# A change to a kernel

A Trainium2 kernel in raw Bass. Each change is traced through the code before it is run; then its result is given, and at the end why.

## The inputs

From the reference program:

~~~python
D_MODEL = 1024
BATCH = 1
SEQ = 256
DEPTH = 2
DEC_BATCH = 8
DEC_SEQ = 4
PAST_LEN = 1024
PAGE_SIZE = 128
N_EVEN = (DEPTH + 1) // 2
N_ODD = DEPTH // 2
H_A = 8
D_A = 64
Q_BLOCK = 128
MIX_A = H_A * D_A
H_B = 4
DK_B = 128
DV_B = 128
CONV_W = 4
DELTA_CHUNK = 64
CONV_DIM = H_B * (2 * DK_B + DV_B)
MIX_B = H_B * DV_B
MIX_EVEN = MIX_A + MIX_B
EVEN_WIDTHS = (MIX_A, MIX_A, MIX_A, H_A, CONV_DIM, H_B, H_B, MIX_B)
EVEN_PROJ = MIX_A * 3 + H_A + CONV_DIM + 2 * H_B + MIX_B
D_C = 2 * D_MODEL
H_C = 8
GD_C = D_C // H_C
CHUNK_C = 128
N_GROUPS = 4
EXPERTS_PER_GROUP = 8
N_EXPERTS = N_GROUPS * EXPERTS_PER_GROUP
TOP_K_INNER = 2
D_EXPERT = 256
EPS = 1e-6
kernel_name = 'fox_deltanet_gmlp_hmoe_step'
~~~

The reference program's inputs, by name, type and shape:

~~~text
x_prompt: float32 [1, 256, 1024]
x_sample: float32 [8, 4, 1024]
cache_k: float32 [1, 80, 128, 8, 64]
cache_v: float32 [1, 80, 128, 8, 64]
cache_logf: float32 [1, 80, 128, 8]
state_delta: float32 [1, 8, 4, 128, 128]
state_conv: float32 [1, 8, 3, 1536]
page_table: int32 [8, 8]
norm_mix: float32 [2, 1024]
norm_ffn: float32 [2, 1024]
norm_final: float32 [1024]
w_in_even: float32 [1, 1024, 3600]
w_out_even: float32 [1, 1024, 1024]
fox_forget_bias: float32 [1, 8]
dn_conv_w: float32 [1, 4, 1536]
dn_a_log: float32 [1, 4]
dn_dt_bias: float32 [1, 4]
dn_norm_w: float32 [1, 128]
w_in_odd: float32 [1, 1024, 4096]
gm_ln_w: float32 [1, 2048]
gm_ln_b: float32 [1, 2048]
gm_spatial_w: float32 [1, 8, 128, 128]
gm_spatial_b: float32 [1, 8, 128]
w_out_odd: float32 [1, 2048, 1024]
moe_router_group: float32 [2, 1024, 4]
moe_router_expert: float32 [2, 1024, 32]
moe_w_gate: float32 [2, 32, 1024, 256]
moe_w_up: float32 [2, 32, 1024, 256]
moe_w_down: float32 [2, 32, 256, 1024]
~~~

## The kernel

This version passes the check below. Parts that the changes do not touch are left out, as marked.

~~~python
from contextlib import ExitStack
import concourse.bass as bass
from concourse import mybir
F32 = mybir.dt.float32
I32 = mybir.dt.int32
ALU = mybir.AluOpType
ACT = mybir.ActivationFunctionType
AX = mybir.AxisListType
P = 128
D = 1024
KD = D // P
TP, NB, QS = 256, 8, 4
TS = NB * QS
T = TP + TS
# ... lines 15 to 17 left out
NPAIR = HA // 2
NPAGE, PG = 8, 128
HB, DB = 4, 128
CW = 4
NCT = 12
XC = (CW - 1) + TP + NB * (CW - 1 + QS)
XS = CW - 1 + TP
# ... lines 25 to 35 left out
ROUNDS = (TP + TS) // EC
# ... lines 37 to 47 left out
SEMS = """x_loaded small_loaded rest_loaded pagetab_loaded ss_done rms_done h_ready hT_ps hT_dve hT_act
 first_ps fz_copied   fz_ln
 proj_ps proj_done w_used kv_ps kv_copied    cs27 cst_done cw_done
  conv_raw conv_done
# ... lines 52 to 58 stand in the diff
 p_rdy p_chain pw_rdy spb_ps spb_act spb_dve g_ps xgd xga gu_ps silu act t_ps at_ev dn_ps y_ev o_ps xadd
 hot_ps hot_act hot_dve
 rr_done  out_misc dve_chain act_chain pool_chain """.split()
class Named(dict):
    __getattr__ = dict.__getitem__
def build(nc, t):
    ctx = ExitStack()
    with ctx:
        def sb(name, shape, dt=F32):
            return ctx.enter_context(nc.sbuf_tensor(name, shape, dt))
# ... lines 69 to 72 left out
        ps = ctx.enter_context(nc.psum_tensor("ps", [P, 8, 512], F32))
        x = sb("x", [P, 3, D])
        htok = sb("htok", [P, 3, D])
        hT = sb("hT", [P, KD, T])
        arena = sb("arena", [P, RSLOTS * UNIT + 5240])
        ring = arena[:, 0:RSLOTS * UNIT].rearrange("p (s n) -> p s n", s=RSLOTS)
        work = arena[:, SLOTS * UNIT:]
        vquad = ring[:, 0:SLOTS, :].rearrange("p (q b) (j c) -> p q b j c", b=4, j=4)
        cum = sb("cum", [P, 2 * P])
        ident = sb("ident", [P, P])
# ... lines 83 to 89 stand in the diff
        esr = sb("esr", [P, NE])
        osel = sb("osel", [P, 15])
        rev = sb("rev", [P, NE])
        nw = sb("nw", [P, 5, KD])
        sm = sb("sm", [P, 520])
        wsm = sb("wsm", [P, KD, 16])
        wr = sb("wr", [P, 2, KD, NG + NE])
        ptab = sb("ptab", [1, NB * NPAGE], I32)
        flag = sb("flag", [1, 4], I32)
        lfp = sb("lfp", [P, 2, NPAGE, 32])
        cs27 = sb("cs27", [P, NCT, 27])
        cst = sb("cst", [P, NCT * P])
# ... lines 102 to 108 stand in the diff
        biasrow, alog, expa, fz = col(46, 16), col(62, 4), col(66, 4), col(70, 48)
        fz3 = fz.rearrange("p (t c) -> p t c", t=3)
        fa = col(118, 48)
        fb = col(166, 48)
# ... lines 113 to 118 left out
        kdc = col(310, 12).rearrange("p (t h) -> p t h", t=3)
# ... lines 120 to 128 left out
        def wk(off, *dims):
            n = 1
            for d in dims:
                n *= d
            a = work[:, off:off + n]
            if len(dims) == 2:
                return a.rearrange("p (a b) -> p a b", a=dims[0])
            if len(dims) == 3:
                return a.rearrange("p (a b c) -> p a b c", a=dims[0], b=dims[1])
            return a
        qkT = wk(0, 8, T)
        xc = wk(2304, NCT, XC)
        cv = wk(6084, NCT, T)
        gT = wk(9540, HB, T)
        A = 10692
        qz = wk(A, NB * NPAIR, HA * QS)
        kbuf = [wk(o, 4, 512) for o in (A + 1024, A + 3072, 2304, A + 7168)]
        kpT = wk(A + 5120, 4, NPAIR, P)
        dsq = wk(A + 7168, 8, T)
        rec = wk(A + 9472, T)
        sS = wk(A + 9472, 1056)
        sO = sS[:, 0:512]
        sPT = wk(A + 10528, 9, P)
        lfx, acx = wk(A + 9472, NPAGE, P), wk(A + 10528, NPAGE, P)
        acc = wk(A + 11680, 2, NPAGE * 32)
        pP = wk(A + 11424, 2, 384)
        pPT = wk(A + 12192, 2, 384)
        vT = wk(A + 11424, 4, T)
        craw = wk(A + 7168, NCT, XC)
        scin = wk(A + 10948, NCT * P)
        cwr = wk(A + 12484, P)
        ktok = htok[:, :, 0:512]
        vtok = htok[:, :, 512:1024]
        mixT = hT
        S0 = wk(0, NB * HB, P)
        dU = wk(A, 3, HB, P)
# ... lines 165 to 171 stand in the diff
        eR = wk(A + 9216, 3, HB, P)
        oT = wk(A + 10752, HB, T)
        Sp = wk(A + 11904, 2, HB, P)
        kdt = htok[:, :, 0:512].rearrange("p t (h e) -> p t h e", h=HB)
        vdt = htok[:, :, 512:1024].rearrange("p t (h e) -> p t h e", h=HB)
# ... lines 177 to 185 stand in the diff
        lnw = wk(12288, DC)
        lnb = wk(14336, DC)
        wmT = wk(16384, HC, P)
        wsn = wk(17408, HC, P)
        wrep = wk(17408, HC * QS)
        wS = wk(17440, HC, TS)
        rep = wk(17696, NB, QS)
# ... lines 193 to 308 left out
        def inv_no(l, i):
            return 3 * min(l, 2) + 2 * max(l - 2, 0) + i + 1
# ... lines 311 to 319 left out
        def _(sp):
            for i, (r0, n) in enumerate(TOK):
                src = t["x_prompt"][0, r0:r0 + n, :] if i < 2 else t["x_sample"].rearrange("b q d -> (b q) d")
                sp.dma_start(x[0:n, i, :], src).then_inc(s.x_loaded, 16)
# ... lines 324 to 332 left out
            for dst, src in small:
                sp.dma_start(dst, src).then_inc(s.small_loaded, 16)
            def load(sl, src):
                sp.dma_start(ring[:, sl, :].rearrange("p (a b) -> p a b", a=src.shape[1]) if len(src.shape) == 3
                             else ring[:, sl, :], src).then_inc(s_w[sl], 16)
# ... lines 338 to 405 left out
            for dst, src in rest:
                sp.dma_start(dst, src).then_inc(s.rest_loaded, 16)
# ... lines 408 to 433 left out
            sp.dma_start(S0[:, :, :], t["state_delta"][0].rearrange("b h k v -> k (b h) v")).then_inc(s.s0_loaded, 16)
# ... lines 435 to 470 left out
            for j, i in enumerate(ROWS_FIRST):
                r0, m = TOK[i]
                sp.wait_ge(s.h_ready, rows_no(4) + j + 1)
                dst = t["y_prompt"][0, r0:r0 + m, :] if i < 2 else t["y_sample"].rearrange("b q d -> (b q) d")
                sp.dma_start(dst, htok[0:m, i, :]).then_inc(s.out_misc, 16)
# ... lines 476 to 478 left out
        def _(pool):
            nonlocal consts_made, ident_made
            n = [0]
            def ch(ins):
                n[0] += 1
                ins.then_inc(s.pool_chain, 1)
                pool.wait_ge(s.pool_chain, n[0])
            def sel(ap, pattern, base, cm, fill=0.0, op=ALU.is_ge):
                ch(nc.gpsimd.affine_select(out=ap, in_=ap, compare_op=op, fill=fill, base=base,
                                           pattern=pattern, channel_multiplier=cm))
            pool.dma_start(ptab[:, :], t["page_table"].rearrange("(o b) n -> o (b n)", o=1)).then_inc(s.pagetab_loaded, 16)
            ch(nc.gpsimd.memset(ident[:, :], 0.0))
            sel(ident[:, :], [[-1, P]], 0, 1, 1.0, ALU.not_equal)
            ident_made = n[0]
            ch(nc.gpsimd.memset(cum[:, :], 1.0))
            sel(ut, [[1, P]], 0, -1)
# ... lines 495 to 497 left out
            sel(negq[:, :], [[-1, P]], 0, 1, -BIG)
            ch(nc.gpsimd.memset(negT[:, :], 0.0))
            sel(negT[:, :], [[1, P]], 0, -1, -BIG)
            ch(nc.gpsimd.memset(lvl[:, :, :], 0.0))
            for l in range(7):
                b = 1 << l
                v = lvl[:, l, :].rearrange("p (n two b) -> p n two b", two=2, b=b)[:, :, 1, :]
                ch(nc.gpsimd.memset(v, 1.0))
                sel(v, [[-2 * b, P // (2 * b)], [0, b]], 0, 1)
                sel(v, [[2 * b, P // (2 * b)], [0, b]], b - 1, -1)
# ... lines 508 to 522 stand in the diff
                ch(nc.gpsimd.iota(pcode[EC * j:EC * (j + 1), :], pattern=[[QE * ECODE, NQ]], base=ECODE * j,
                                  channel_multiplier=1, allow_small_or_imprecise_dtypes=True))
            ch(nc.gpsimd.iota(turn_of[:, :], pattern=[[-QE * ECODE, NQ]], base=0, channel_multiplier=0,
                              allow_small_or_imprecise_dtypes=True))
# ... lines 527 to 554 left out
                                       cvp[bass.ds(page, 1)].rearrange("a (p j) h d -> (a p) (j h d)", j=4))\
                            .then_inc(s_v[qd], 16)
            for grp in range(2):
                for qd in range(2):
# ... lines 559 to 564 stand in the diff
            tr = nc.tensor.transpose
            def hT_copied(n, k):
                pe.wait_ge((s.hT_dve, s.hT_act)[k % 2], 4 * n + k // 2 + 1)
            def transpose_k(n, k):
                if k >= 4:
                    hT_copied(n, k - 4)
                for i, (r0, m) in enumerate(TOK):
                    last = tr(ps[:, k % 4, r0:r0 + m], x[0:m, i, k::KD], ident[0:m, 0:m])
                last.then_inc(s.hT_ps, 1)
            def transpose_tile(src, j, late=()):
                for k in range(KD):
                    for jj in range(j + 1) if j == 2 and k in late else (j,):
# ... lines 577 to 580 left out
                        last = tr(ps[:, k, r0:r0 + m], src[0:m, i, k::KD], ident[0:m, 0:m])
                    if j == 2:
                        last.then_inc(s.hT_ps, 1)
            def spin(bank, n):
                for _ in range(n):
                    mm(ps[:, bank, 0:2 * P], ident[:, :], cum[:, 0:2 * P], start=True, stop=True)
            def out_proj(j, c):
# ... lines 588 to 595 left out
                for qr in range(4):
                    last = mm(ps[TS * qr:TS * (qr + 1), 4, 0:QC], mixT[:, 2 * j + c, TP:T],
# ... lines 598 to 602 left out
            for _ in range(20):
                mm(ps[:, 0, 0:P], ident[:, :], ident[:, :], start=True, stop=True)
# ... lines 605 to 607 left out
            def small():
# ... lines 609 to 615 left out
                tr(ps[:, 6, 0:48], cwr[0:48, :], ident[0:48, 0:48]).then_inc(s.first_ps, 1)
                for c in range(NCT):
                    last = tr(ps[:, 5, 24 * c:24 * (c + 1)], scin[0:24, P * c:P * (c + 1)], ident[0:24, 0:24])
                last.then_inc(s.first_ps, 1)
            for c in range(28):
# ... lines 621 to 640 left out
                if c >= 25:
# ... lines 642 to 644 left out
                    for j in range(3 * (c - 25), min(3 * (c - 25) + 3, 8)):
                        if j >= 3:
                            pe.wait_ge(s.dl_qk, j - 2)
                        mm(ps[:, 5 + j % 3, 0:T], bc(ident[0:8, j:j + 1], [8, P]), rec[0:8, :], start=True,
                           stop=True).then_inc(s.dl_ss_ps, 1)
            pe.wait_ge(s.proj_done, 28)
            for j in range(6):
# ... lines 652 to 654 left out
                for c in range(4):
                    src = qkT[:, 4 + c, r0:r0 + m] if j % 2 == 0 else vT[:, c, r0:r0 + m]
# ... lines 657 to 666 left out
            def pa_scores(h):
# ... lines 668 to 672 left out
                for qb, c0, nk in ((0, 0, P), (1, P, TP)):
# ... lines 674 to 680 left out
                    last = mm(b[:, c0 + nk - P:c0 + nk], ident[:, :], negq[:, :], start=False, stop=True,
                              skip_group_check=True)
# ... lines 683 to 690 left out
            def pa_out(h):
# ... lines 692 to 698 left out
                mm(b[:, 0:TP], vtok[:, 0, P * pr:P * (pr + 1)], pPT[:, h % 2, 0:TP], start=True, stop=False,
                   skip_group_check=True)
                mm(b[:, P:TP], vtok[:, 1, P * pr:P * (pr + 1)], pPT[:, h % 2, TP:384], start=False, stop=True,
                   skip_group_check=True).then_inc(s.pa_o_ps, 1)
# ... lines 703 to 734 left out
            for grp in range(2):
# ... lines 736 to 738 left out
                for pg in range(NPAGE):
# ... lines 740 to 742 left out
                    if pg:
                        mm(b, acx[:, pg - 1, :], one.rearrange("p (j a) -> p j a", j=4), start=False, stop=False,
                           skip_group_check=True)
                mm(ps[:, 2, 0:TS], acx[:, NPAGE - 1, :], one[:, 0:TS], start=True, stop=False,
                   skip_group_check=True)
# ... lines 748 to 763 left out
                for j in range(9):
                    if j % 4 == 0:
                        pe.wait_ge(s.sa_exp, 3 * grp + j // 4 + 1)
                    if j == 8:
                        last = tr(ps[0:TS, 7, 0:P], sS[:, 1024:1056], ident[:, :])
                    else:
                        last = tr(ps[:, 5 + j // 4, P * (j % 4):P * (j % 4 + 1)], sS[:, P * j:P * (j + 1)], ident[:, :])
                last.then_inc(s.sa_pt_ps, 1)
                pe.wait_ge(s.sa_pt, grp + 1)
                for qd in range(2):
                    pe.wait_ge(s_v[qd], 256 * (grp + 1))
                    for j in range(4):
                        for bl in range(4):
                            mm(ps[32 * bl:32 * bl + 32, 7, :], sPT[:, 4 * qd + j, 32 * bl:32 * bl + 32],
                               vquad[:, qd, bl, j], start=qd == 0 and j == 0, stop=False, skip_group_check=True)\
                                .then_inc(s.vpage_free, 1)
                for bl in range(4):
                    last = mm(ps[32 * bl:32 * bl + 32, 7, :], sPT[0:TS, 8, 32 * bl:32 * bl + 32], vtok[0:TS, 2, :],
                              start=False, stop=True, skip_group_check=True)
                last.then_inc(s.sa_o_ps, 1)
                pe.wait_ge(s.sa_o, 3 * grp + 1)
                for c in range(NPAIR):
                    last = tr(ps[:, 5, P * c:P * (c + 1)], sO[:, P * c:P * (c + 1)], ident[:, :])
# ... lines 787 to 789 left out
            for j in range(6):
# ... lines 791 to 793 left out
                for c in range(4):
                    last = tr(ps[0:m, j % 3, P * c:P * (c + 1)], cv[:, (4 if j % 2 == 0 else 8) + c, r0:r0 + m],
                              ident[:, :])
# ... lines 797 to 811 left out
            for i, (r0, m) in enumerate(TOK):
                if i:
                    pe.wait_ge(s.dl_kk, 2 * i)
                for w in range(2):
                    for h in range(HB):
                        last = mm(ps[0:m, w, P * h:P * h + m], cv[:, 4 + h, r0:r0 + m],
                                  cv[:, (4 if w == 0 else 0) + h, r0:r0 + m], start=True, stop=True)
                last.then_inc(s.dl_kk_ps, 1)
            pe.wait_ge(s.dl_kk, 6)
            pe.wait_ge(s.dl_eR, 3)
            pe.wait_ge(s.dl_dt, 12)
            for l in range(7):
                for i in inv_tiles(l):
                    pe.wait_ge(s.dl_mt, inv_no(l, i))
                    pe.wait_ge(s.dl_t, 1 + (2 * inv_no(l - 1, i) if l else 0))
# ... lines 827 to 830 left out
                    last.then_inc(s.dl_u_ps, 1)
                for i in inv_tiles(l):
                    m = TOK[i][1]
                    pe.wait_ge(s.dl_u, inv_no(l, i))
# ... lines 835 to 840 left out
                    last.then_inc(s.dl_t_ps, 1)
            pe.wait_ge(s.dl_scaled, 2)
            pe.wait_ge(s.dl_t, 3 + 2 * inv_no(5, 1))
            for i, (r0, m) in enumerate(TOK):
# ... lines 845 to 847 left out
                    last = mm(ps[:, 2 * i + 1, P * h:P * h + m], kbe[0:m, i, h, :], dTT[0:m, i, h, 0:m], start=True, stop=True)
                last.then_inc(s.dl_w_ps, 1)
            def state_step(i, bank):
# ... lines 851 to 873 stand in the diff
                if h >= 2:
                    pe.wait_ge(s.dl_o, h - 1)
                for i in range(2):
                    mm(b[:, P * i:P * (i + 1)], wv[:, i, h, :], dQK[:, i, h, :], start=(i == 0), stop=False,
# ... lines 878 to 892 stand in the diff
                o_prompt(h)
                o_sample(h)
# ... lines 895 to 906 stand in the diff
            pe.wait_ge(s.dl_osq, 1)
            for h in range(HB):
                last = mm(ps[0:8, 6, 0:T], osel[:, 7 - h:15 - h], osq[:, h, :], start=h == 0, stop=h == HB - 1)
# ... lines 910 to 918 left out
            pe.wait_ge(s.dl_vexp, NB)
# ... lines 920 to 927 left out
            def moe(layer, n):
# ... lines 929 to 939 left out
                for i, (r0, m) in enumerate(TOK):
                    last = tr(ps[0:m, 5, 36 * i:36 * i + 36], lgT[0:36, r0:r0 + m], ident[0:36, 0:36])
# ... lines 942 to 955 left out
                def round_(r, part):
# ... lines 957 to 988 left out
                    def spread():
                        pe.wait_ge(s.meta_rdy, layer + 1)
                        for a, src in enumerate((sp1, sp2, w1, w2)):
                            for i, (r0, m) in enumerate(TOK):
                                last = mm(ps[:, (5, 6, 7, 2)[a], r0:r0 + m], bc(src[0:m, i, :], [m, P]), ident[0:m, 0:m],
# ... lines 994 to 1174 left out
            tr(ps[:, 7, 0:HC], bs8[0:HC, :], ident[0:HC, 0:HC]).then_inc(s.ws_ps, 1)
# ... lines 1176 to 1255 left out
        def _(act):
            n = [0]
            A_ = nc.scalar.activation
            def ch(ins):
                n[0] += 1
                ins.then_inc(s.act_chain, 1)
                act.wait_ge(s.act_chain, n[0])
# ... lines 1263 to 1265 left out
            def hT_odd(n_, k):
                act.wait_ge(s.hT_ps, KD * n_ + k + 1)
                if n_ % 2:
                    A_(hT[:, k, :], ps[:, k % 4, 0:T], ACT.Copy).then_inc(s.hT_act, 1)
                else:
                    A_(hT[:, k, :], ps[:, k, 0:T], ACT.Copy, scale=nw[:, n_, k:k + 1]).then_inc(s.hT_act, 1)
            def scale_rows(n_, i):
                m = TOK[i][1]
                act.wait_ge(s.rr_done, rms_no(n_) + 1)
                A_(htok[0:m, i, :].rearrange("t (k p) -> t p k", k=KD), x[0:m, i, :].rearrange("t (p k) -> t p k", k=KD),
                   ACT.Copy, scale=rr[0:m, 3 * n_ + i:3 * n_ + i + 1]).then_inc(s.h_ready, 1)
# ... lines 1277 to 1313 left out
            for c in range(28):
                act.wait_ge(s.proj_ps, c + 1)
                b = ps[:, c % 4, :]
                if c < 12:
                    A_(xc[:, c, 3:XS], b[:, 0:TP], ACT.Copy)
                    A_(xc[:, c, XS:XC].rearrange("p (b w) -> p b w", b=NB)[:, :, 3:7],
                       b[:, TP:T].rearrange("p (b w) -> p b w", b=NB), ACT.Copy).then_inc(s.proj_done, 1)
                elif c < 16:
                    A_(gT[:, c - 12, :], b[:, 0:T], ACT.Silu).then_inc(s.proj_done, 1)
                elif c < 24:
                    A_(qkT[:, c - 16, :], b[:, 0:T], ACT.Copy, scale=DA ** -0.5 if c < 20 else 1.0)\
                        .then_inc(s.proj_done, 1)
                else:
                    A_(vT[:, c - 24, :], b[:, 0:T], ACT.Copy).then_inc(s.proj_done, 1)
# ... lines 1328 to 1332 left out
                if c == 14:
                    act.wait_ge(s.proj_done, NCT)
                    A_(cs27[:, :, 0:24].rearrange("p c (b w) -> p c b w", b=NB),
                       xc[:, :, XS:XC].rearrange("p c (b w) -> p c b w", b=NB)[:, :, :, 4:7], ACT.Copy)\
                        .then_inc(s.cs27, 1)
                    A_(cs27[:, :, 24:27], xc[:, :, TP:TP + 3], ACT.Copy).then_inc(s.cs27, 1)
                if c == 16:
                    act.wait_ge(s.conv_done, NCT)
                    A_(dsq[:, :, :], cv[:, 0:8, :], ACT.Square).then_inc(s.dl_sq, 1)
# ... lines 1342 to 1344 left out
            def store_rows(i):
                r0, m = TOK[i]
                for nm, src in (("k", ktok), ("v", vtok)):
                    if i < 2:
                        dst = t[nm + "_prompt"][0, 0, r0:r0 + m].rearrange("l h d -> l (h d)")
                    else:
                        dst = t[nm + "_sample"][0].rearrange("b l h d -> (b l) (h d)")
                    act.dma_start(dst, src[0:m, i, :]).then_inc(s.out_misc, 16)
                dst = t["logf_prompt"][0, 0, r0:r0 + m] if i < 2 else t["logf_sample"][0].rearrange("b l h -> (b l) h")
                act.dma_start(dst, lf[0:m, i, :]).then_inc(s.out_misc, 16)
            ch(A_(fz1[:, 0:1], epsb, ACT.Exp))
            for h in range(HA):
# ... lines 1357 to 1359 left out
                for qb, c0, nk in ((0, 0, P), (1, P, TP)):
# ... lines 1361 to 1365 left out
                A_(pPT[:, h % 2, :], ps[:, 2 + h % 2, 0:384], ACT.Copy).then_inc(s.pa_pt, 1)
# ... lines 1367 to 1372 left out
            for grp in range(2):
                for m in range(32 * grp, 32 * grp + 32, 2):
# ... lines 1375 to 1377 left out
                    A_(kpT[:, m % 4].rearrange("p c (b a) -> p c a b", b=4),
                       ps[:, 3 + m % 5, :].rearrange("p (c a b) -> p c a b", c=NPAIR, b=4),
                       ACT.Copy).then_inc(s.kt_act, 1)
# ... lines 1381 to 1388 left out
                ch(A_(sPT[:, 0:8, :], ps[:, 5:7, :].rearrange("p a (b c) -> p (a b) c", c=P), ACT.Copy))
                A_(sPT[0:TS, 8, :], ps[0:TS, 7, 0:P], ACT.Copy).then_inc(s.sa_pt, 1)
            for i in range(3):
                m = TOK[i][1]
                act.wait_ge(s.dl_R_ps, i + 1)
                src = ps[:, 3 + i, :].rearrange("p (h c) -> p h c", h=HB)[:, :, 0:m]
                A_(eR[:, i, :, 0:m], src, ACT.Exp).then_inc(s.dl_eR, 1)
            act.wait_ge(s.dl_cols, 1)
            ch(A_(egc, gcc, ACT.Exp))
            A_(kdc, kdc, ACT.Exp).then_inc(s.dl_cols, 1)
            for i in range(3):
                m = TOK[i][1]
                act.wait_ge(s.dl_dt, 4 * (i + 1))
                A_(dDT[0:m, i, :, 0:m], dDT[0:m, i, :, 0:m], ACT.Exp).then_inc(s.dl_dtx, 1)
            act.wait_ge(s.dl_scaled, 1)
            for i in range(3):
                m = TOK[i][1]
                for h in range(HB):
                    A_(kbe[0:m, i, h, :], kdt[0:m, i, h, :], ACT.Copy, scale=bex[0:m, i, h:h + 1])
                    A_(vb[0:m, i, h, :], vb[0:m, i, h, :], ACT.Copy, scale=beta[0:m, i, h:h + 1])
            act.wait_ge(s.dl_cols, 2)
# ... lines 1410 to 1416 stand in the diff
                src = ps[:, 2 * i + 1, :].rearrange("p (h c) -> p h c", h=HB)
# ... lines 1418 to 1428 stand in the diff
            act.wait_ge(s.dl_st_out, 1)
            act.dma_start(t["delta_prompt"][0, 0].rearrange("h k v -> k h v"), Sp[:, 1]).then_inc(s.out_misc, 16)
            act.wait_ge(s.dl_su, 8)
            act.dma_start(t["delta_sample"][0].rearrange("b h k v -> k (b h) v"), S0[:, :, :]).then_inc(s.out_misc, 16)
            def moe(layer, n_):
                norm_stats(n_)
                act.wait_ge(s.rl_ps, 2 * layer + 1)
                A_(lgT[0:36, :], ps[0:36, 4, 0:T], ACT.Copy).then_inc(s.rl_sb, 1)
# ... lines 1437 to 1443 left out
                def round_(r, part):
# ... lines 1445 to 1447 left out
                    def rows_in(q):
                        for k in range(1, KD, 2):
                            W(s.g_ps, KD * NQ, KD * q + k + 1)
                            A_(xgT[:, q % 2, k, :], ps[:, row_bank(k), 0:P], ACT.Copy, scale=nw[:, n_, k:k + 1])\
                                .then_inc(s.xga, 1)
                    def turn(q):
# ... lines 1454 to 1457 left out
                        if first and q == 0:
                            for a in (0, 2):
                                act.wait_ge(s.spb_ps, 4 * layer + a + 1)
                                A_(spb[:, a, :], ps[:, (5, 6, 7, 2)[a], 0:T], ACT.Copy).then_inc(s.spb_act, 1)
                        W(s.t_ps, NQ, q + 1)
                        A_(avT[:, q % 2], ps[:, 2, 0:FT * P].rearrange("p (f c) -> p f c", f=FT), ACT.Copy)\
# ... lines 1464 to 1467 left out
                        A_(ysb[:, 0:512], ps[:, 3, :], ACT.Copy).then_inc(s.y_ev, 1)
                        if first and q == X_TURN - 1:
                            act.wait_ge(s.hot_ps, 10 * layer + 2)
                            A_(hot_pT, ps[0:EC, 6, 0:T], ACT.Copy).then_inc(s.hot_act, 1)
                        if first and q == X_TURN:
# ... lines 1473 to 1475 left out
                            A_(hot_avT, ps[:, 7, 0:FT * EC].rearrange("p (f c) -> p f c", f=FT), ACT.Copy)\
                                .then_inc(s.hot_act, 1)
                            act.wait_ge(s.hot_ps, 10 * layer + 5)
                            A_(hot_y[:, 0:512], ps[0:EC, 6, :], ACT.Copy).then_inc(s.hot_act, 1)
# ... lines 1480 to 1513 left out
            def gelu(ev, dst, sums):
                if ev in ("s0", "s1"):
                    for qr in range(4):
                        un = 4 * (ev == "s1") + qr
                        acc_ = {"accum_out": lsum[0:TS, 16 + un:17 + un]} if sums else {}
                        last = A_(dst[0:TS, 2, QC * un:QC * (un + 1)], ps[TS * qr:TS * (qr + 1), 4, 0:QC], ACT.Gelu,
                                  scale=rr[0:TS, 8:9], **acc_)
                else:
                    n, i = ev
                    acc_ = {"accum_out": lsum[:, 8 * i + n:8 * i + n + 1]} if sums else {}
                    last = A_(dst[:, i, 512 * n:512 * (n + 1)], ps[:, (2 * n + i) % 4, :], ACT.Gelu,
                              scale=rr[:, 6 + i:7 + i], **acc_)
# ... lines 1526 to 1529 left out
            for ev in U_ORDER:
# ... lines 1531 to 1539 left out
                if e == 3:
                    act.wait_ge(s.gm_sq, 3)
                    A_(lrs, lss, ACT.Sqrt, scale=1.0 / DC, bias=epsb).then_inc(s.gm_sq, 1)
            act.wait_ge(s.gm_sum, 6)
            act.dma_start(t["chunk_v"][0].rearrange("b l c -> (b l) c"), vrow[0:TS, 2, :]).then_inc(s.out_misc, 16)
            for c in range(NU):
                h, e = c // 2, c % 2
                act.wait_ge(s.gm_t_ps, c + 1)
                A_(uT[:, c, :], ps[:, 7 if e == 0 else 5 + h % 2, 0:T], ACT.Copy).then_inc(s.gm_t, 1)
# ... lines 1549 to 1551 left out
        def _(dve):
            V = nc.vector
            n = [0]
            def ch(ins):
                n[0] += 1
                ins.then_inc(s.dve_chain, 1)
                dve.wait_ge(s.dve_chain, n[0])
# ... lines 1559 to 1615 left out
            W_ = XC - 3
            for c in range(NCT):
# ... lines 1618 to 1620 left out
                for w in range(CW):
                    sc = cwc[:, w * NCT + c:w * NCT + c + 1]
                    src = xc[:, c, w:w + W_]
# ... lines 1624 to 1650 left out
            for h in range(HA + 2):
                if h < HA:
                    dve.wait_ge(s.pa_s_ps, h + 1)
                    for qb, c0, nk in ((0, 0, P), (1, P, TP)):
# ... lines 1655 to 1657 left out
                    for qb, c0, nk in ((0, 0, P), (1, P, TP)):
# ... lines 1659 to 1666 left out
                if h >= 2:
                    g, o = h - 2, 64 * (h % 2)
                    dve.wait_ge(s.pa_o_ps, h - 1)
                    V.tensor_copy(mixT[o:o + 64, g // 2, 0:TP], ps[o:o + 64, 4 + g % 2, 0:TP]).then_inc(s.pa_o, 1)
            for g in range(2):
                last = V.tensor_copy(eg[0:TS, g, :].rearrange("p (b h q) -> p b h q", b=4, h=HA),
                                     bc(ident[0:TS, 16 * g:16 * g + 16].rearrange("p (b h q) -> p b h q", h=1, q=QS),
                                        [TS, 4, HA, QS]))
# ... lines 1675 to 1677 left out
            for pg in range(NPAGE):
                dst, src = acc[:, :, 32 * pg:32 * pg + 32], lfp[:, :, pg, :]
                if pg == 0:
                    last = V.tensor_copy(dst, src)
                else:
                    last = V.tensor_tensor(dst, src, acc[:, :, 32 * pg - 32:32 * pg], ALU.add)
                ch(last)
            def spread(grp):
                for dst, src in ((lfx, lfp[:, grp].rearrange("p n b -> p (n b)")), (acx, acc[:, grp, :])):
                    last = V.tensor_copy(dst.rearrange("p n (b q) -> p (n b) q", q=QS),
                                         bc(src.rearrange("p (b q) -> p b q", q=1), [P, NPAGE * 32, QS]))
                last.then_inc(s.ks_done, 1)
            spread(0)
            for grp in range(2):
# ... lines 1692 to 1706 left out
                for e in range(2):
                    dst = mixT[64 * e:64 * e + 64, 0:NPAIR, TP + 16 * grp:TP + 16 * grp + 16]\
                        .rearrange("p c (b q) -> p c b q", b=4)
                    for c in range(NPAIR):
                        src = ps[64 * e:64 * e + 64, 5, P * c:P * (c + 1)].rearrange("p (b j) -> p b j", b=4)
                        last = V.tensor_copy(dst[:, c], src[:, :, 8 * c + 4 * e:8 * c + 4 * e + 4])
# ... lines 1713 to 1721 left out
            for i in range(3):
                m = TOK[i][1]
                ch(V.tensor_copy(gcc[0:m, i, :], ps[0:m, 6, 4 * i:4 * i + 4]))
                last = V.tensor_tensor(kdc[0:m, i, :], ps[0:m, 6, 16 + 4 * i:20 + 4 * i], gcc[0:m, i, :], ALU.subtract)
            last.then_inc(s.dl_cols, 1)
            dve.wait_ge(s.dl_eR, 3)
            for i in range(3):
                m = TOK[i][1]
                for h in range(HB):
                    V.scalar_tensor_tensor(dDT[0:m, i, h, 0:m], ps[0:m, 3 + i, P * h:P * h + m], gcc[0:m, i, h:h + 1],
                                           negT[:, :] if i < 2 else negTS, ALU.subtract, ALU.add,
                                           ).then_inc(s.dl_dt, 1)
            dve.wait_ge(s.dl_cols, 2)
            V.tensor_tensor(bex, beta, egc, ALU.mult).then_inc(s.dl_scaled, 1)
            for i in range(3):
                m = TOK[i][1]
                dve.wait_ge(s.dl_kk_ps, i + 1)
# ... lines 1739 to 1745 stand in the diff
                ch(V.tensor_copy(dT[:, i], idb))
                last = V.tensor_copy(dTT[:, i], idb)
            last.then_inc(s.dl_t, 1)
            dve.wait_ge(s.dl_t, 1)
            def inv_m(l):
                for i in inv_tiles(l):
                    m = TOK[i][1]
                    V.tensor_tensor(dMT[0:m, i, :, 0:m], dLT[0:m, i, :, 0:m],
                                    bc(lvl[0:m, l, 0:m].rearrange("p (o c) -> p o c", o=1), [m, HB, m]),
                                    ALU.mult).then_inc(s.dl_mt, 1)
            inv_m(0)
            for l in range(7):
                for i in inv_tiles(l):
                    m = TOK[i][1]
                    dve.wait_ge(s.dl_u_ps, inv_no(l, i))
                    V.tensor_tensor(dU[0:m, i, :, 0:m], inv_ps(i, 0),
                                    bc(beta[0:m, i, :].rearrange("p (h o) -> p h o", o=1), [m, HB, m]),
                                    ALU.mult).then_inc(s.dl_u, 1)
                if l < 6:
                    inv_m(l + 1)
                for i in inv_tiles(l):
                    m = TOK[i][1]
                    dve.wait_ge(s.dl_t_ps, inv_no(l, i))
                    if l < 6:
                        V.tensor_tensor(dT[0:m, i, :, 0:m], dT[0:m, i, :, 0:m], inv_ps(i, 1), ALU.subtract)\
                            .then_inc(s.dl_t, 1)
                    V.tensor_tensor(dTT[0:m, i, :, 0:m], dTT[0:m, i, :, 0:m], inv_ps(i, 2), ALU.subtract)\
                        .then_inc(s.dl_t, 1)
# ... lines 1774 to 1802 stand in the diff
                                       bc(eR[:, 2, h, QS - 1:TS:QS].rearrange("p (b o) -> p b o", o=1), [P, NB, P]),
# ... lines 1804 to 1812 stand in the diff
            dve.wait_ge(s.dl_orms, 2)
            for h in range(HB):
# ... lines 1815 to 1821 stand in the diff
            def add_out(used):
                dve.wait_ge(s.w_used, used)
                for i in range(2):
                    for hf in range(2):
# ... lines 1826 to 1833 left out
            def first_of(dst, eq, width, base):
# ... lines 1835 to 1837 left out
                ch(V.tensor_tensor(dst, eq, bc(mr, [P, 3, width]), ALU.is_equal))
            def moe(layer, n_):
# ... lines 1840 to 1850 left out
                V.tensor_tensor(d4, lg[:, :, 0:NG], bc(m4, [P, 3, NG]), ALU.subtract).then_inc(s.rt_e4x, 1)
# ... lines 1852 to 1870 left out
                V.tensor_tensor(ex2, v2, v1, ALU.subtract).then_inc(s.rt_e4x, 1)
# ... lines 1872 to 2066 left out
            for h in range(HC):
                V.tensor_tensor(wS[0:TS, h, :].rearrange("p (b q) -> p b q", b=NB),
                                bc(wrep[0:TS, QS * h:QS * (h + 1)].rearrange("p (o q) -> p o q", o=1), [TS, NB, QS]),
                                same.rearrange("p (b q) -> p b q", b=NB), ALU.mult).then_inc(s.ws_done, 1)
            dve.wait_ge(s.gm_v, NPROJ)
            for i, (r0, m) in enumerate(TOK):
                ch(V.tensor_reduce(lmu[0:m, i:i + 1], lsum[0:m, 8 * i:8 * i + (4 if i < 2 else 8)], AX.X, ALU.add))
                ch(V.tensor_scalar(lmu[0:m, i:i + 1], lmu[0:m, i:i + 1], 1.0 / DC, None, ALU.mult))
                V.tensor_scalar(vrow[0:m, i, :], vrow[0:m, i, :], lmu[0:m, i:i + 1], None,
                                ALU.subtract).then_inc(s.gm_sum, 1)
# ... lines 2077 to 2133 left out
~~~

## The check

Each version is built for the chip and then run in the instruction-level simulator with its race detector on. The run must end, and the outputs must be finite and agree with the reference within bounds. A version can fail by a data race, a semaphore race, a deadlock, NaN or inf, wrong values, a read of memory that it has not written, or a refusal by the build. The simulator fills memory that was never written with NaN and refuses most reads of bytes that still belong to an earlier tile. The race detector takes semaphore waits and drains, with what follows from them, as order. Queue order serves between TensorE's matmuls and transposes, except in the row-tile case below; on another engine it does not order a compute instruction's write after an earlier compute instruction's read, whatever the distance. It also counts as data races, when nothing orders them, two engines on one PSUM bank and 32-partition quadrant, reads included; two matmuls from different row tiles of one tiling mode into one bank and quadrant; and two Pool instructions in which different Q7 cores both read or both write the same 16 partitions, the cores being counted from each operand's start partition. A wait on an engine's compute instruction covers its earlier compute instructions. Most reads of SBUF or PSUM bytes last written under another tensor's name are refused, padding included.

## Change 1, to the kernel above

~~~diff
--- before.py
+++ after.py
@@ -52,7 +52,7 @@
  pa_s_ps pa_max pa_exp pa_p pa_pt_ps pa_pt pa_o_ps pa_o
  kpage_free vpage_free kt_ps kt_act kt_dve ks_done bias_pages sa_s_ps sa_max sa_exp sa_pt_ps sa_pt sa_o_ps sa_o
  s0_loaded dl_sq dl_ss_ps dl_rms dl_qk dl_tok_ps dl_tok dl_R_ps dl_eR dl_cols_ps dl_cols dl_dt dl_dtx dl_kk_ps dl_kk
- dl_mt dl_u_ps dl_u dl_t_ps dl_t dl_scaled dl_w_ps dl_w dl_qdec   dl_s_ps dl_s
+ dl_zero dl_qs dl_mt dl_u_ps dl_u dl_t_ps dl_t dl_scaled dl_w_ps dl_w dl_qdec   dl_s_ps dl_s
  dl_o_ps dl_o dl_osq dl_oss_ps dl_orms dl_mixed dl_vexp dl_su_ps dl_su dl_st_out
   x_new ws_loaded ws_ps ws_done   gm_v_ps gm_v gm_u_ps gm_u gm_sum gm_sq
  gm_m_ps gm_m gm_t_ps gm_t gm_o_ps rl_ps rl_sb rt_e4x rt_exp2 rt_oh rank_ps flag_ready meta_rdy
@@ -83,7 +83,8 @@
         neg2 = sb("neg2", [P, 2 * P])
         negq, negT = neg2[:, 0:P], neg2[:, P:2 * P]
         lvl = sb("lvl", [P, 7, P])
-        msk = sb("msk", [TS, 5, TS])
+        msk = sb("msk", [TS, 4, TS])
+        bsel = sb("bsel", [P, NB])
         code = sb("code", [P, QE * EC])
         pcode = sb("pcode", [P, NQ])
         turn_of = sb("turn_of", [P, NQ])
@@ -102,7 +103,6 @@
         lfn = sb("lfn", [TS, P])
         ut, one = cum[:, 0:P], cum[:, P:2 * P]
         same, utS, negTS, negQS = (msk[:, i, :] for i in range(4))
-        bsel = msk[:, 4, 0:NB]
         def col(i, n=1):
             return sm[:, i:i + n]
         ss, rms, rr, epsb = col(0, 15), col(15, 15), col(30, 15), col(45)
@@ -165,7 +165,11 @@
         dDT = dU
         dMT = wk(A + 1536, 3, HB, P)
         dT = wk(A + 3072, 3, HB, P)
-        vexp = wk(A, NB, HB * P)
+        wqf = wk(A, HB * 2 * NB * (TS + QS))
+        wqz = wqf.rearrange("p (a c) -> p a c", a=2 * HB)
+        wqd = wqf.rearrange("p (h w b c) -> p h w b c", h=HB, w=2, b=NB)
+        v4, q4 = wk(A + 2304, P), wk(A + 2432, P)
+        vexp = wk(A, NB, P)
         dLT = wk(A + 4608, 3, HB, P)
         dQK = wk(A + 6144, 3, HB, P)
         dTT = wk(A + 7680, 3, HB, P)
@@ -177,9 +181,8 @@
         vb, wkT, wv = vdt, dT, dLT
         kbe = wk(4096, 3, HB, P)
         osr = wk(4096, T)
-        wq = wk(5632, HB, NB, 2 * QS)
+        k4, dq4 = wk(5632, P), wk(5760, TS)
         osq = wk(A + 6144, HB, T)
-        vsT = wk(A + 1536, HB * TS)
         eg = wk(A + 12704, 2, P)
         vrow = wk(0, 3, DC)
         urow = wk(6144, 3, DC)
@@ -508,15 +511,16 @@
             m4d = msk[:, :, :].rearrange("p m (b q) -> p m b q", q=QS)
             ch(nc.gpsimd.memset(msk[:, 0:2, :], 1.0))
             ch(nc.gpsimd.memset(msk[:, 2:4, :], 0.0))
-            ch(nc.gpsimd.memset(msk[:, 4, :], 1.0))
+            ch(nc.gpsimd.memset(bsel[:, :], 1.0))
             for m, fill in ((0, 0.0), (1, 0.0), (2, -BIG), (3, -BIG)):
                 sel(m4d[:, m], [[-QS, NB], [0, QS]], 0, 1, fill)
                 sel(m4d[:, m], [[QS, NB], [0, QS]], QS - 1, -1, fill)
             sel(utS, [[1, TS]], 0, -1)
             sel(negTS, [[1, TS]], 0, -1, -BIG)
             sel(negQS, [[-1, TS]], 0, 1, -BIG)
-            sel(bsel, [[-QS, NB]], 0, 1)
-            sel(bsel, [[QS, NB]], QS - 1, -1)
+            for h in range(HB):
+                sel(bsel[TS * h:TS * (h + 1), :], [[-QS, NB]], 0, 1)
+                sel(bsel[TS * h:TS * (h + 1), :], [[QS, NB]], QS - 1, -1)
             ch(nc.gpsimd.iota(code[:, :].rearrange("p (e c) -> p e c", e=QE), pattern=[[ECODE, QE], [1, EC]], base=0,
                               channel_multiplier=0, allow_small_or_imprecise_dtypes=True))
             for j in range(QE):
@@ -559,6 +563,8 @@
                     if grp:
                         pool.wait_ge(s.vpage_free, 16 * qd + 16)
                     v_load(grp, qd)
+            pool.wait_ge(s.dl_t_ps, inv_no(6, 1))
+            nc.gpsimd.memset(wqf, 0.0).then_inc(s.dl_zero, 1)
         @block.tensor
         def _(pe):
             mm = nc.tensor.matmul
@@ -851,23 +857,23 @@
                 for h in range(HB):
                     last = mm(ps[:, bank, P * h:P * (h + 1)], kdt[:, i, h, :], wv[:, i, h, :], start=True, stop=True)
                 last.then_inc(s.dl_s_ps, 1)
-            def from_states(heads):
-                for h in heads:
+            def from_states():
+                for w in range(2):
                     for b in range(NB):
-                        last = mm(ps[:, 5, 64 * h + 8 * b:64 * h + 8 * (b + 1)], S0[:, HB * b + h, :], wq[:, h, b, :],
-                                  start=True, stop=True)
+                        for h in range(HB):
+                            last = mm(ps[TS * h:TS * (h + 1), 5, P * w:P * (w + 1)], wqz[:, 2 * h + w, TS * b:TS * (b + 1)],
+                                      S0[:, HB * b + h, :], start=b == 0, stop=b == NB - 1)
                 return last
             pe.wait_ge(s.dl_w, 6)
             state_step(0, 2)
             pe.wait_ge(s.dl_qdec, 1)
             pe.wait_ge(s.s0_loaded, 16)
-            from_states((0, 1))
+            from_states().then_inc(s.dl_s_ps, 1)
             pe.wait_ge(s.dl_s, 1)
             for h in range(HB):
                 last = mm(ps[:, 3, P * h:P * (h + 1)], wkT[:, 1, h, :], Sp[:, 0, h, :], start=True, stop=True)
             last.then_inc(s.dl_s_ps, 1)
-            from_states((2, 3)).then_inc(s.dl_s_ps, 1)
-            pe.wait_ge(s.dl_s, 2)
+            pe.wait_ge(s.dl_s, 3)
             state_step(1, 2)
             def o_prompt(h):
                 b = ps[:, 6 + h % 2, :]
@@ -878,15 +884,12 @@
                        skip_group_check=True)
                 mm(b[:, P:TP], Sp[:, 0, h, :], cv[:, h, P:TP], start=False, stop=False, skip_group_check=True)
             def o_sample(h):
-                mm(ps[:, 6 + h % 2, TP:T], wv[0:TS, 2, h, :], dQK[0:TS, 2, h, 0:TS], start=False, stop=True,
-                   skip_group_check=True).then_inc(s.dl_o_ps, 1)
+                o, hs = ps[:, 6 + h % 2, TP:T], slice(TS * h, TS * (h + 1))
+                mm(o, q4[hs, :], ident[hs, hs], start=False, stop=False, skip_group_check=True)
+                mm(o, v4[hs, :], dq4[hs, :], start=False, stop=True, skip_group_check=True).then_inc(s.dl_o_ps, 1)
             o_prompt(0)
-            pe.wait_ge(s.dl_s, 3)
-            for h in range(HB):
-                last = tr(ps[0:TS, 4, P * h:P * (h + 1)], vsT[:, TS * h:TS * (h + 1)], ident[:, :])
-            last.then_inc(s.dl_s_ps, 1)
             o_prompt(1)
-            pe.wait_ge(s.dl_s, 4)
+            pe.wait_ge(s.dl_qs, 1)
             o_sample(0)
             o_sample(1)
             for h in (2, 3):
@@ -895,12 +898,12 @@
             def broadcast(h):
                 mm(ps[:, (5, 6, 7, 5)[h], 0:T], bc(ident[0:8, h:h + 1], [8, P]), osr[0:8, :], start=True,
                    stop=True).then_inc(s.dl_oss_ps, 1)
-            vx = vexp.rearrange("p b (h e) -> p b h e", h=HB)
             def state_change(j):
-                h, q = j // 2, j % 2
+                q, h = j // HB, j % HB
                 if j >= 2:
                     pe.wait_ge(s.dl_su, j - 1)
-                mm(ps[:, 6 + j % 2, :], kdt[0:TS, 2, h, :], vx[0:TS, 4 * q:4 * q + 4, h, :], start=True,
+                hs = slice(TS * h, TS * (h + 1))
+                mm(ps[:, 6 + j % 2, :], k4[hs, :], vexp[hs, 4 * q:4 * q + 4, :], start=True,
                    stop=True).then_inc(s.dl_su_ps, 1)
             pe.wait_ge(s.dl_st_out, 1)
             out_proj(0, 0)
@@ -1410,7 +1413,8 @@
             for i in range(3):
                 m = TOK[i][1]
                 for h in range(HB):
-                    last = A_(kdt[0:m, i, h, :], kdt[0:m, i, h, :], ACT.Copy, scale=kdc[0:m, i, h:h + 1])
+                    last = A_(kdt[:, i, h, :] if i < 2 else k4[TS * h:TS * (h + 1), :], kdt[0:m, i, h, :], ACT.Copy,
+                              scale=kdc[0:m, i, h:h + 1])
             last.then_inc(s.dl_scaled, 1)
             for i in range(3):
                 act.wait_ge(s.dl_w_ps, i + 1)
@@ -1418,11 +1422,14 @@
                 if i < 2:
                     A_(wkT[:, i], src, ACT.Copy).then_inc(s.dl_w, 1)
                 else:
-                    A_(wq[:, :, :, 0:QS], src[:, :, 0:TS].rearrange("p h (b q) -> p h b q", q=QS), ACT.Copy).then_inc(s.dl_w, 1)
+                    act.wait_ge(s.dl_zero, 1)
+                    A_(wqd[:, :, 0, :, 0:QS], src[:, :, 0:TS].rearrange("p h (b q) -> p h b q", q=QS), ACT.Copy).then_inc(s.dl_w, 1)
+            act.wait_ge(s.dl_s_ps, 2)
+            A_(q4, ps[:, 5, P:2 * P], ACT.Copy).then_inc(s.dl_qs, 1)
             for h in range(HB):
                 act.wait_ge(s.dl_o_ps, h + 1)
                 A_(oT[:, h, :], ps[:, 6 + h % 2, 0:T], ACT.Copy).then_inc(s.dl_o, 1)
-            act.wait_ge(s.dl_o, HB + 1)
+            act.wait_ge(s.dl_o, HB)
             A_(osq[:, :, :], oT[:, :, :], ACT.Square).then_inc(s.dl_osq, 1)
             act.wait_ge(s.dl_oss_ps, 1)
             A_(osr[0:8, :], ps[0:8, 6, 0:T], ACT.Sqrt, scale=1.0 / DB, bias=epsb[0:8]).then_inc(s.dl_orms, 1)
@@ -1739,7 +1746,12 @@
                 dve.wait_ge(s.dl_dtx, i + 1)
                 for w, dst in ((0, dLT), (1, dQK)):
                     src = ps[0:m, w, :].rearrange("p (h c) -> p h c", h=HB)[:, :, 0:m]
-                    V.tensor_tensor(dst[0:m, i, :, 0:m], src, dDT[0:m, i, :, 0:m], ALU.mult).then_inc(s.dl_kk, 1)
+                    if i == 2 and w:
+                        for h in range(HB):
+                            last = V.tensor_tensor(dq4[TS * h:TS * (h + 1), :], src[:, h, :], dDT[0:m, i, h, 0:m], ALU.mult)
+                        last.then_inc(s.dl_kk, 1)
+                    else:
+                        V.tensor_tensor(dst[0:m, i, :, 0:m], src, dDT[0:m, i, :, 0:m], ALU.mult).then_inc(s.dl_kk, 1)
             dve.wait_ge(s.dl_kk, 6)
             idb = bc(ident[:, :].rearrange("p (o c) -> p o c", o=1), [P, HB, P])
             for i in range(3):
@@ -1774,29 +1786,29 @@
             dve.wait_ge(s.dl_t, 3 + 2 * inv_no(5, 1))
             for i in range(2):
                 V.tensor_tensor(cv[:, 0:HB, P * i:P * (i + 1)], cv[:, 0:HB, P * i:P * (i + 1)], eR[:, i], ALU.mult)
-            V.tensor_tensor(wq[:, :, :, QS:2 * QS], cv[:, 0:HB, TP:T].rearrange("p h (b q) -> p h b q", q=QS),
+            dve.wait_ge(s.dl_zero, 1)
+            V.tensor_tensor(wqd[:, :, 1, :, 0:QS], cv[:, 0:HB, TP:T].rearrange("p h (b q) -> p h b q", q=QS),
                             eR[:, 2, :, 0:TS].rearrange("p h (b q) -> p h b q", q=QS), ALU.mult).then_inc(s.dl_qdec, 1)
             hv = lambda b: ps[:, b, :].rearrange("p (h c) -> p h c", h=HB)
             for i in range(3):
                 m = TOK[i][1]
                 dve.wait_ge(s.dl_w_ps, i + 1)
                 V.tensor_copy(wv[0:m, i], hv(2 * i)[0:m]).then_inc(s.dl_w, 1)
-            sq = ps[:, 5, 0:256].rearrange("p (h b c) -> p h b c", h=HB, b=NB)
             dve.wait_ge(s.dl_s_ps, 1)
             V.tensor_copy(Sp[:, 0], hv(2)).then_inc(s.dl_s, 1)
             dve.wait_ge(s.dl_s_ps, 2)
+            for h in range(HB):
+                last = V.tensor_tensor(v4[TS * h:TS * (h + 1), :], wv[0:TS, 2, h, :], ps[TS * h:TS * (h + 1), 5, 0:P],
+                                       ALU.subtract)
+            last.then_inc(s.dl_s, 1)
+            dve.wait_ge(s.dl_s_ps, 3)
             V.tensor_tensor(wv[:, 1], wv[:, 1], hv(3), ALU.subtract).then_inc(s.dl_s, 1)
-            dve.wait_ge(s.dl_s_ps, 3)
-            V.tensor_copy(vsT.rearrange("p (h b c) -> p h b c", h=HB, b=NB), sq[:, :, :, 0:QS]).then_inc(s.dl_s, 1)
             ch(V.tensor_tensor(Sp[:, 1], Sp[:, 0], bc(eR[:, 1, :, P - 1:P], [P, HB, P]), ALU.mult))
             dve.wait_ge(s.dl_s_ps, 4)
             V.tensor_tensor(Sp[:, 1], Sp[:, 1], hv(2), ALU.add).then_inc(s.dl_st_out, 1)
-            dve.wait_ge(s.dl_s_ps, 5)
-            V.tensor_tensor(wv[0:TS, 2], wv[0:TS, 2], hv(4)[0:TS], ALU.subtract).then_inc(s.dl_s, 1)
-            dve.wait_ge(s.dl_s, 4)
+            dve.wait_ge(s.dl_s, 2)
             for b in range(NB):
-                V.tensor_scalar(vexp[0:TS, b, :], wv[0:TS, 2].rearrange("p h e -> p (h e)"), bsel[:, b:b + 1], None,
-                                ALU.mult).then_inc(s.dl_vexp, 1)
+                V.tensor_scalar(vexp[:, b, :], v4, bsel[:, b:b + 1], None, ALU.mult).then_inc(s.dl_vexp, 1)
             S04 = S0.rearrange("p (b h) e -> p b h e", h=HB)
             for h in range(HB):
                 last = V.tensor_tensor(S04[:, :, h, :], S04[:, :, h, :],
@@ -1804,9 +1816,6 @@
                                        ALU.mult)
             ch(last)
             dve.wait_ge(s.dl_o, HB)
-            os_ = oT[:, :, TP:T].rearrange("p h (b q) -> p h b q", q=QS)
-            V.tensor_tensor(os_, os_, sq[:, :, :, QS:2 * QS], ALU.add).then_inc(s.dl_o, 1)
-            dve.wait_ge(s.dl_o, HB + 1)
             V.scalar_tensor_tensor(gT, oT, onw, gT, ALU.mult, ALU.mult)
             dve.wait_ge(s.dl_orms, 1)
             V.reciprocal(osr[0:8, :], osr[0:8, :]).then_inc(s.dl_orms, 1)
@@ -1815,7 +1824,7 @@
                 dve.wait_ge(s.dl_oss_ps, 2 + h)
                 V.tensor_tensor(mixT[:, 4 + h, :], gT[:, h, :], ps[:, (5, 6, 7, 5)[h], 0:T], ALU.mult).then_inc(s.dl_mixed, 1)
             for j in range(8):
-                h, q = j // 2, j % 2
+                q, h = j // HB, j % HB
                 dve.wait_ge(s.dl_su_ps, j + 1)
                 V.tensor_tensor(S04[:, 4 * q:4 * q + 4, h, :], S04[:, 4 * q:4 * q + 4, h, :],
                                 ps[:, 6 + j % 2, :].rearrange("p (b e) -> p b e", b=4), ALU.add).then_inc(s.dl_su, 1)
~~~

### Trace

1. Hunks in order.
- `SEMS` gains `dl_zero`, `dl_qs`.
- `msk` shrinks to 4 planes; `bsel` becomes its own `[P, NB]` tensor; the old view goes.
- New views: `wqf` at A (2304 words), `wqz`, `wqd`, `v4` at A+2304, `q4` at A+2432; `vexp` becomes 8×128 at A.
- `k4` at 5632, `dq4` at 5760; `wq`, `vsT` go.
- Pool: `bsel` memset, selects per 32 partitions.
- Pool: waits `dl_t_ps`, zeroes `wqf`, increments `dl_zero`.
- PE `from_states`: bank 5, four quadrants, accumulation over `b`; `dl_s_ps` reordered; `dl_s` wait 2 becomes 3.
- PE `o_sample`: row tiles `hs` into banks 6/7; transposes into bank 4 go; wait on `dl_qs`.
- PE `state_change`: operands at `hs`, `q, h` reindexed.
- ACT: `k4`, `wqd[..0..]`, `q4` writes; `dl_o` wait becomes `HB`.
- DVE: `dq4`, `wqd[..1..]`, `v4`, `vexp` writes; the `os_` add goes; `q, h` reindexed.

2. Shapes. `wqf` = 4·2·8·36 = 2304, so each `wqz` row has 288 columns. `wqd` puts batch b at 36b..36b+3, which inside window `TS*b` = 32b is local column 4b..4b+3. b=0: columns 0–3; b=4: 144–147 in window 128–159; b=7: 252–255 in window 224–255. Batch b+1 starts at 36b+36 ≥ 32b+32, outside the window. The block-diagonal layout is right.

3. Overlap with older data. `wqf` covers `dU`/`dDT` (A..A+1536) and `dMT` up to A+2304; `v4`, `q4` lie in `dMT`. All are views of `arena`, so one tensor name. Pool waits `dl_t_ps` ≥ `inv_no(6,1)` = 6+8+2 = 16. With three tiles for l=0,1 and two for l=2..6 the total is 16, the last increment. PE waited `dl_u` and `dl_mt` before those matmuls, so the DVE writes and PE reads of `dU`, `dMT` precede the memset. DVE's `dDT` reads sit behind `dl_kk` 6, which PE waited on. ACT and DVE both wait `dl_zero` before writing `wqd`. Closed. `k4`, `dq4` take bytes 5632–5792 of the old `wq`, just past `kbe` (4096–5632).

4. Semaphore counts. `dl_s_ps`: 1 `state_step(0,2)`, 2 `from_states`, 3 bank 3, 4 `state_step(1,2)`, all from PE. `dl_s`: 1 `Sp[:,0]`, 2 `v4`, 3 `wv[:,1]`, all from DVE. PE's `dl_s` 3 covers `wv[:,1]` and `v4`. `dl_o` now totals 4, all ACT. `dl_kk` still totals 6. No wait is unreachable, and each of these has one producer. The first wait inside `state_step` is left out.

5. Accumulation in `from_states`. Output `ps[32h:32h+32, 5, P*w:...]` is column tile h, with K=128. The Trainium skill, "PSUM — Partial Sum Buffer", states that a first matmul clears the written-bits of the bank only in the quadrants it writes, and leaves data. The four h groups use different quadrants. The w=1 group starts after w=0 ends, so w=0 data stays readable. Values survive. Inputs: `dl_w` 6 covers ACT's `wqd` write, `dl_qdec` covers DVE's.

6. Bank 5 readers. ACT: `act.wait_ge(s.dl_s_ps, 2)` then `A_(q4, ps[:, 5, P:2 * P], ACT.Copy)`, all 128 partitions. DVE: `dve.wait_ge(s.dl_s_ps, 2)` then four `tensor_tensor` reading `ps[TS*h:TS*(h+1), 5, 0:P]`, quadrants 0–3. Is either ordered after the other? Between ACT's `wqd` write and its `q4` copy the only printed wait is `dl_s_ps` 2. PE's increment 2 carries what PE had waited on: `dl_w` 6, `dl_qdec` 1, `s0_loaded`, none of which covers the `v4` instructions, since those need that same increment. On DVE, between the `Sp[:,0]` copy and the `v4` loop the only wait is `dl_s_ps` 2; `dl_qs` is waited only by PE. Lines 1410–1428 and 1774–1802 all stand in the diff, so no wait is hidden. Both engines are released by the same increment. The same PSUM page states that a ScalarE read and a VectorE read on one bank and quadrant collide even at disjoint columns, and the check counts this. Before the change only DVE read bank 5 here (`sq`). Finding: an unordered ACT/DVE pair on bank 5, every quadrant.

7. Row tiles in `o_sample`. Operands at partitions 32h, K=32. h=0 goes to bank 6, h=1 to bank 7, h=2 to bank 6, h=3 to bank 7. Row tile 2 follows row tile 0 on bank 6, but `o_prompt(2)` waits `dl_o` ≥ 1, which follows ACT's read after `dl_o_ps` 1. For h=3 `dl_o` ≥ 2 orders it likewise. `ident[hs, hs]` starts at the same partition as `q4[hs]`. Closed.

8. Row tiles in `state_change`. j=0: h=0, bank 6; j=2: h=2, bank 6, waits `dl_su` 1; j=4: h=0, bank 6, waits 3; j=7: h=3, bank 7, waits 6. Each same-bank predecessor is covered. j=0 and j=1 carry no such wait; the lines before the calls are partly left out. j=1 on bank 7 follows `o_sample(3)`, covered by `dl_osq` 1 after `dl_o` 4. DVE uses the same `q, h`.

9. `vexp` (A..A+1024) overwrites `wqf`, which PE read in `from_states`; DVE has waited `dl_s_ps` 4. `dve.wait_ge(s.dl_s, 2)` orders the `v4` read. `bsel` and `v4` both start at partition 0.

10. Partition-shifted operands. `k4[32h:]` from `kdt[0:32]`, `dq4[32h:]` from partition 0, and `v4` with `wv[0:TS]` against PSUM at 32h. The Trainium skill, "VectorE: DVE Perf Modes", says the back end compares start partitions of SBUF inputs; here each instruction has one SBUF tensor input, so that refusal does not apply. ACT's input and scale both start at 0. Whether an output may start in another quadrant, the skill does not settle for the builder.

11. Pool selects on `bsel[32h:32h+32]` go through `ch`, which waits after each, so differing Q7 cores are ordered. The correct mask needs the channel index counted from the operand's start; the same form appears in the `pcode` iota. A wrong index would give wrong values only at the end. The `wqf` memset spans all partitions.

12. Removed waits: `dl_s` 3 and 4 around the bank 4 transposes, DVE's `dl_s_ps` 5 and `dl_o` HB+1. `v4` for `o_sample` is covered by the earlier `dl_s` 3; DVE's `dl_o` 4 still precedes the `oT` read.

13. Weighing. No build refusal follows from the printed lines, and counts close without deadlock. The bank 5 pair of step 6 has no ordering on any schedule and is met before any output comparison. The forecast is a data race, a PSUM bank conflict between ACT's `q4` copy and DVE's `v4` subtracts.

Verdict before the run: it fails with a data race (chance of passing: 4 in 100).

### Result

The version failed with a data race.

~~~text
PsumBankConflict: PSUM bank conflict (core 0): Activation READ(ps) and the earlier DVE READ(ps) both use PSUM bank 5, partitions 0-31, and nothing orders them: the earlier instruction is DVE instruction #423 and engine Activation is only synchronized with DVE instructions through #421.
Prior Instruction I-12673 : DVE TensorTensor wait:S[dl_s_ps]>=2 out=[dt.float32@arena_set+29380:[[42104, 32], [1, 128]]] in=[dt.float32@arena_set+32708:[[42104, 32], [1, 128]], dt.float32@ps_set+2560:[[4096, 32], [1, 128]]] op=AluOpType.subtract 
Current Instruction I-11013 : ACT Activation wait:S[dl_s_ps]>=2 out=[dt.float32@arena_set+29508:[[42104, 128], [1, 128]]] in=[dt.float32@ps_set+2688:[[4096, 128], [1, 128]], 0, 1, 0] func=ActivationFunctionType.Copy  update:S[dl_qs]++1
~~~

## Trying a fix

Step 6 found this fault. The message's prior instruction is the DVE subtract into `v4` on partitions 0-31, and the current one is ACT's `q4` copy. Both wait only for `dl_s_ps` 2. ACT needs order after all four subtracts, and their last one raises `dl_s` to 2.

~~~diff
--- before.py
+++ after.py
@@ -1426,4 +1426,5 @@
                     A_(wqd[:, :, 0, :, 0:QS], src[:, :, 0:TS].rearrange("p h (b q) -> p h b q", q=QS), ACT.Copy).then_inc(s.dl_w, 1)
             act.wait_ge(s.dl_s_ps, 2)
+            act.wait_ge(s.dl_s, 2)
             A_(q4, ps[:, 5, P:2 * P], ACT.Copy).then_inc(s.dl_qs, 1)
             for h in range(HB):
~~~

The added wait puts the `q4` copy after all four `v4` reads of bank 5. It makes no cycle: those subtracts need PE's second `dl_s_ps` increment, not `dl_qs`. The third `dl_s` increment comes from DVE after the two counted ones, so no count changes. The remaining risk is a second fault hidden by the first: the shifted partitions, the Pool selects on `bsel`, or row tiles around banks 6 and 7. The printed lines favour a pass. Chance of passing: 82 in 100.

The patched version passed the check.

The run confirms that the added `dl_s` 2 wait orders the two bank 5 reads and that no second fault shows in the check; the patched version was not run on a chip. The patch cures the fault. It gives up the overlap of the `q4` copy with the `v4` subtracts. A DVE wait on `dl_qs` before those subtracts would be another place to mend.

## Why change 1 failed

The rule comes from the check's statement and from the Trainium skill, "PSUM — Partial Sum Buffer": two engines on one bank and quadrant collide, read against read and at disjoint columns included. Before the change only DVE read these results, through `sq`. By that page a chip would be harmed when the reads overlap: status 1004 and wrong data read (not run).

The trace in hindsight. Step 6 decided it. The last sentence of step 4 is false: the body of `state_step` starts at line 851, stands whole in the diff and holds no wait; the waits stand before its calls (`dl_w` 6, `dl_s` 3). In step 3 the offsets 5632–5792 count fp32 elements, not bytes. In step 6 line 1417 stands in the printed kernel, not in the diff; it holds no wait. None of these touches the verdict. Step 8 rested partly on left-out lines (the calls of `state_change`), and step 3 inferred the tiles of `inv_tiles` from `inv_no`. Step 8 also passed over `broadcast`, which writes banks 5, 6 and 7 from operands of 8 partitions; its calls are left out. The patched version keeps the lines of steps 10 and 11, so the doubts of steps 10 and 11 (outputs in another quadrant, channel index of the `bsel` selects) close for the build and the simulator, not for the chip.

To carry over. When a change gives a PSUM bank a second engine, reading or writing, compare bank and quadrant of the two accesses, not columns, and check whether one semaphore increment releases both. They need different banks or quadrants, or an order between them from semaphore waits and drains and what follows from them, direct or through a third engine.
